# A change to a kernel

A Trainium2 kernel in raw Bass. Each change is traced through the code before it is run; then its result is given, and at the end why.

## The inputs

From the reference program:

~~~python
D_MODEL = 1024
BATCH = 1
SEQ = 256
DEPTH = 2
D_CONV = D_MODEL // 2
D_POOL = D_MODEL // 2
CONV_K = 31
POOL_WINDOWS = (2, 4, 8, 16)
N_POOL_GROUPS = len(POOL_WINDOWS)
POOL_GROUP = D_POOL // N_POOL_GROUPS
POOL_OUT_GROUP = D_MODEL // N_POOL_GROUPS
N_BRANCHES = 2
D_IN = 2 * D_CONV + D_POOL + N_BRANCHES * D_MODEL
N_EXPERT_GROUPS = 4
EXPERTS_PER_GROUP = 8
N_EXPERTS = N_EXPERT_GROUPS * EXPERTS_PER_GROUP
TOP_K = 2
D_EXPERT = D_MODEL // 4
N_MOD = 6
EPS = 1e-6
HEAD_DIM = 64
N_HEADS = D_MODEL // HEAD_DIM
SWA_Q_HEADS = N_HEADS // 2
SWA_KV_HEADS = max(1, SWA_Q_HEADS // 4)
MOBA_HEADS = N_HEADS - SWA_Q_HEADS
SWA_WIDTH = SWA_Q_HEADS * HEAD_DIM
SWA_KV_WIDTH = SWA_KV_HEADS * HEAD_DIM
MOBA_WIDTH = MOBA_HEADS * HEAD_DIM
MIX_WIDTH = SWA_WIDTH + MOBA_WIDTH
IN_COLS = SWA_WIDTH + 2 * SWA_KV_WIDTH + 3 * MOBA_WIDTH
SWA_WINDOW = 128
SWA_BLOCK = 128
MOBA_BLOCK = 256
MOBA_TOPK = 3
MOBA_Q_CHUNK = 128
T5_BUCKETS = 32
T5_MAX_DIST = 128
N_MOD_2 = 9
def setup_inputs(seed=0):
    out = dict(first_inputs(seed))
    for name, value in second_inputs(seed + 1).items():
        if name != "x":
            out[name + "_2"] = value
    return out
def setup_inputs(seed=0):
    import zlib
    import numpy as np
    out = dict(_drawn_inputs(seed))
    spreads = {}
    factors = {'conv_b': 4.547,
     'conv_ln_g': 3.743,
     'conv_ln_b': 7.085,
     'b_conv_out': 5.677,
     'b_router_group': 27.118,
     'b_router_expert': 6.597,
     'mix_b_in_2': 5.396,
     'attn_sinks_2': 4.4,
     'group_gain_2': 7.184,
     'ada_b_2': 2.836}
    for name, (base, spread) in spreads.items():
        noise = np.random.default_rng([zlib.crc32(name.encode()), seed]).standard_normal(out[name].shape)
        drawn = base * np.exp(spread * noise) if base else spread * noise
        out[name] = __import__('jax').numpy.asarray(drawn.astype(out[name].dtype))
    for name, factor in factors.items():
        out[name] = (out[name] * factor).astype(out[name].dtype)
    return out
~~~

## The kernel

This version passes the check below. Parts that the changes do not touch are left out, as marked.

~~~python
import itertools
import math
from contextlib import ExitStack
import numpy as np
import concourse.bass as bass
from concourse import mybir
F32 = mybir.dt.float32
F32R = mybir.dt.float32r
ALU = mybir.AluOpType
ACT = mybir.ActivationFunctionType
X = mybir.AxisListType.X
P = 128
T = 256
D = 1024
KD = D // P
# ... lines 16 to 28 left out
NE = GRP * EPG
NL = GRP + NE
HD = 64
NH = 16
SWA = 8
WIN = 128
BUCKETS = 32
MAX_DIST = 128
NEG = -1e30
UNITS_FF = 2816 // 256
RING = 4
BUF = 3 * KD * 256
COLS = 768
AC = COLS // P
ARENA = 10560
# ... lines 44 to 49 stand in the diff
EXPERT_1 = [16 + e for e in range(28)] + [45, 46, 48, 50]
AHEAD_1 = [44, 47, 49]
AHEAD_AT = {26: 0, 29: 1, 30: 2}
AHEAD_SUM = {28: 0, 30: 1, 31: 2}
UNITS_1 = 48
ADA_2 = [None] * AHEAD + [5 + 2 * i for i in range(9)]
FFN_2A = [3, 4] + [6 + 2 * i for i in range(9)]
MIX_2, OUT_2 = [23, 24, 25], [26, 27, 28]
AHEAD_2 = [29, 31, 32]
FFN_2B = [30] + [33 + e for e in range(10)]
UNITS_2 = 40
assert UNITS_1 % RING == 0 and UNITS_2 % RING == 0
PIECE = 1024
SPLITS = 3
PIECES_FF = 6 * UNITS_FF
# ... lines 65 to 80 left out
NAMES = ("vec_t vec ada_acc ada_sum ada_mod sq sum std rstd hn h proj ev v conv ln1 lnc lnq ln2 lnd lnr lnz lns "
         "upad pooled yb_t yb ya_t ya mix o_t xm log_t log ada_part lexp pad ht_t ht sel rank route gath_t gath "
# ... lines 83 to 86 left out
def build(nc, a, out, scratch):
    with ExitStack() as ctx:
# ... lines 89 to 92 left out
        ring = sb("ring", [P, RING, BUF])
# ... lines 94 to 102 left out
        bias = sb("bias", [P, NH, T])
        acc = sb("acc", [P, 2, COLS])
# ... lines 105 to 107 left out
        ones = sb("ones", [P, P])
# ... lines 109 to 114 left out
        cvec = sb("cvec", [P, 2 * KD])
# ... lines 116 to 122 left out
        before = sb("before", [P, P])
        ahead = sb("ahead", [P, AHEAD * AC])
# ... lines 125 to 129 left out
        ps = ctx.enter_context(nc.psum_tensor("ps", [P, 8, 512], F32))
# ... lines 131 to 188 left out
        first_in, consts, init_t, init_v, bias_w, bias_r, bias_m, out_s, out_e, fin = (
            sem(n) for n in "first_in consts init_t init_v bias_w bias_r bias_m out_s out_e fin".split())
        arrived, all_in, layer_go = sem("arrived"), sem("all_in"), sem("layer_go")
        cleared = [sem(n) for n in NAMES] + [sem(n) for n in ("act_own", "dve_own", "pool_own", "pe_own")]
        S = Named(**{n: s for n, s in zip(NAMES, cleared)})
# ... lines 194 to 208 left out
        def wait_landed(eng, blk, l, unit, extra=0, parts=(0, 1)):
            for part in parts:
                eng.wait_ge(landed[unit % RING][part], (turn(blk, l, unit) + extra + 1) * (32, 16)[part])
        def release(eng, unit, parts=(0, 1)):
            for part in parts:
                eng.sem_inc(free[unit % RING][part], 1)
        def units_in(u):
            return u - 1 if u >= AHEAD else 1
        def boundary(eng, own, n, clears=False):
            eng.drain().then_inc(arrived, 1)
            if clears:
                eng.wait_ge(arrived, (n + 1) * 4)
                eng.sem_inc(all_in, 1)
# ... lines 222 to 227 left out
        def w3(unit):
            return ring[:, unit % RING, :].rearrange("p (g k n) -> p g k n", g=3, k=KD)
        def wada(unit):
            return ring[:, unit % RING, :].rearrange("p (k n) -> p k n", k=KD)
        def wdown(unit):
            return ring[:, unit % RING, 2 * KD * 256:].rearrange("p (c n) -> p c n", c=2)
# ... lines 234 to 261 left out
        def _(sp):
            def acquire(blk, l, unit, extra=0, parts=(0, 1)):
                for part in parts:
                    sp.wait_ge(free[unit % RING][part], turn(blk, l, unit) + extra + 1)
            def send(unit, i, dst, src):
                sp.dma_start(dst, src).then_inc(landed[unit % RING][i // 2], 16)
# ... lines 268 to 270 left out
            def ada_columns(unit, w, l, cols):
                for i, (k0, k1) in enumerate(THIRDS):
                    send(unit, i, wada(unit)[:, k0:k1, :], kpn(w[bass.ds(l, 1)], cols, k0, k1))
            def ada_unit(blk, l, w, u, extra=0, col=None):
                unit = (ADA_1, ADA_2)[blk][u]
                acquire(blk, l, unit, extra)
                ada_columns(unit, w, l, slice(u * COLS, (u + 1) * COLS) if col is None else bass.ds(col, COLS))
            def ahead_unit(blk, l, u):
                unit = (AHEAD_1, AHEAD_2)[blk][u]
                cols = slice(u * COLS, (u + 1) * COLS)
                with sp.If(l < L - 1):
# ... lines 282 to 285 left out
                with sp.Else():
# ... lines 287 to 289 left out
                    else:
                        sp.sem_inc(landed[unit % RING][0], 32)
                        sp.sem_inc(landed[unit % RING][1], 16)
            def group_unit(blk, l, unit, w, groups):
                acquire(blk, l, unit)
                wl = w[bass.ds(l, 1)]
# ... lines 296 to 304 left out
            def expert_unit(blk, l, unit, e, extra=0):
                acquire(blk, l, unit, extra, (0,))
                n = KD * 256
                for g, w in enumerate((a.w_expert_gate, a.w_expert_up)):
                    send(unit, g, ring[:, unit % RING, g * n:(g + 1) * n], w[bass.ds(l, 1), bass.ds(e, 1)].rearrange(
                        "a b (p k) n -> p (a b k n)", k=KD))
                acquire(blk, l, unit, extra, (1,))
                send(unit, 2, ring[:, unit % RING, 2 * n:], a.w_expert_down[bass.ds(l, 1), bass.ds(e, 1)].rearrange(
                    "a b (p c) n -> p (a b c n)", c=2))
            def ffn_unit(l, f, unit, e, extra=0):
                acquire(1, l, unit, extra, (0,))
                for g, w in enumerate((a.ffn_w_gate_2, a.ffn_w_up_2)):
                    send(unit, g, w3(unit)[:, g], w[bass.ds(l, 1), f, :, bass.ds(e * 256, 256)].rearrange(
                        "a (k p) n -> p (a k) n", p=P))
                acquire(1, l, unit, extra, (1,))
                send(unit, 2, wdown(unit), a.ffn_w_down_2[bass.ds(l, 1), f, bass.ds(e * 256, 256), :].rearrange(
                    "a (k p) n -> p (a k) n", p=P))
            def rows_1(l):
                lc = bass.ds(l, 1)
                def rows(name, src):
                    at, n = ROWS_1[name]
                    sp.dma_start(stg[at:at + n, 0, :], src[lc, :].rearrange("a (k p) -> (a k) p", p=P)
                                 ).then_inc(rows_in, 16)
                rows("norm1", a.mixer_norm_g)
                rows("ada", a.b_ada)
                rows("conv_b", a.conv_b)
                rows("ln_g", a.conv_ln_g)
                rows("ln_b", a.conv_ln_b)
                rows("out_b", a.b_conv_out)
                rows("pool_s", a.pool_scale)
                rows("norm2", a.ffn_norm_g)
                sp.dma_start(stg[0:TAPS * KC, 1, :], a.conv_w[lc].rearrange("a j (c p) -> (a j c) p", p=P)
                             ).then_inc(rows_in, 16)
            def rows_2(l):
                lc = bass.ds(l, 1)
                def put(dst, src):
                    sp.dma_start(dst, src).then_inc(rows_in, 16)
# ... lines 342 to 352 left out
            def next_rows(blk, l):
                with sp.If(l < L - 1):
                    sp.wait_ge(rows_read, l + L * blk + 1)
                    (rows_1, rows_2)[blk](nc.s_assert_within(l + 1, 1, L - 1, skip_runtime_bounds_check_because=
                                                             "this way is taken only where l < L - 1"))
                if blk == 0:
                    with sp.Else():
                        sp.wait_ge(rows_read, L)
                        rows_2(0)
            xin = tA.rearrange("p k t -> p (k t)").rearrange("p (h d) -> p h d", h=TH)
            sp.dma_start(stg[0:8, 0, :], a.c[0].rearrange("(k p) -> k p", p=P)).then_inc(first_in, 16)
            sp.dma_start(stg[8:16, 0, :], a.c_2[0].rearrange("(k p) -> k p", p=P)).then_inc(first_in, 16)
            sp.dma_start(stg[16:24, 0, :], a.final_norm_g.rearrange("(k p) -> k p", p=P)).then_inc(first_in, 16)
            sp.dma_start(rt[0:BUCKETS, 0:NH], a.rel_bias_2).then_inc(first_in, 16)
            sp.dma_start(rt[0:BUCKETS, 16:16 + 384], a.bucket_onehot).then_inc(first_in, 16)
            sp.dma_start(gb.rearrange("p k t -> p (k t)")[0:NH, 0:384], a.mask).then_inc(first_in, 16)
            sp.dma_start(xin, a.x[0].rearrange("(h p) d -> p h d", p=P)).then_inc(first_in, 16)
# ... lines 370 to 382 stand in the diff
                lc = bass.ds(l, 1)
                sp.dma_start(wr[:, :, 0:GRP], a.w_router_group[lc].rearrange("a (k p) n -> p (a k) n", p=P)
                             ).then_inc(small[0], 16)
                sp.dma_start(wr[:, :, GRP:NL], a.w_router_expert[lc].rearrange("a (k p) n -> p (a k) n", p=P)
                             ).then_inc(small[0], 16)
                sp.dma_start(rb[:, 0:GRP], a.b_router_group[lc, :].to_broadcast([P, GRP])).then_inc(small[0], 16)
                sp.dma_start(rb[:, GRP:NL], a.b_router_expert[lc, :].to_broadcast([P, NE])).then_inc(small[0], 16)
                for u in range(1, 5):
                    group_unit(0, l, WIN_1[u], a.w_in, WIN_GROUPS[u])
                ada_unit(0, l, a.w_ada, 3)
                acquire(0, l, BRANCH_1)
                wo = ring[:, BRANCH_1 % RING, 0:4 * D].rearrange("p (k n) -> p k n", k=KC)
                for half in range(2):
                    cols = slice(half * 512, half * 512 + 512)
                    send(BRANCH_1, half, wo[:, :, cols], kpn(a.w_conv_out[lc], cols, 0, KC))
                send(BRANCH_1, 2, ring[:, BRANCH_1 % RING, 4 * D:5 * D].rearrange("p (g n) -> p g n", g=KC),
                     a.pool_w[lc].rearrange("a g p n -> p (a g) n"))
                for u in (4, 5):
                    ada_unit(0, l, a.w_ada, u)
                for j in range(2):
                    group_unit(0, l, OUT_1[j], a.w_out, [2 * j, 2 * j + 1])
                for u in (6, 7):
                    ada_unit(0, l, a.w_ada, u)
                with sp.Fori(0, NE // RING - 1) as i:
# ... lines 407 to 414 left out
            with sp.Fori(0, L) as l:
                ffn_unit(l, 0, FFN_2A[0], 0)
                ffn_unit(l, 0, FFN_2A[1], 1)
                sp.wait_ge(layer_go, l + L + 2)
                lc = bass.ds(l, 1)
                def put(dst, src):
                    sp.dma_start(dst, src).then_inc(small[1], 16)
# ... lines 422 to 427 left out
                with sp.Fori(0, 2) as i:
                    for j in range(4):
                        ada_unit(1, l, a.ada_w_2, 3 + j, i * 2, (i * 4 + 3 + j) * COLS)
                        ffn_unit(l, 0, FFN_2A[2 + j], i * 4 + 2 + j, i * 2)
                ada_unit(1, l, a.ada_w_2, 11)
# ... lines 433 to 440 left out
                for u in range(1, AHEAD):
                    ahead_unit(1, l, u)
                with sp.Fori(0, 2) as i:
# ... lines 444 to 449 left out
            sp.wait_ge(out_e, 4)
            otile = tA.rearrange("p k t -> p (k t)").rearrange("p (h d) -> p h d", h=TH)
            sp.dma_start(out[0].rearrange("(h p) d -> p h d", p=P), otile).then_inc(fin, 16)
            sp.wait_ge(fin, 16)
        @block.tensor
        def _(pe):
# ... lines 456 to 463 left out
            def sum_squares(n, parts=1, bank=2, order=range(KD)):
                for i, k in enumerate(order):
# ... lines 466 to 468 left out
                    last = mm(ps[:, bank, half * T:half * T + T], ones[:], tA[:, k, :],
                              start=(i % per == 0), stop=(i % per == per - 1))
                last.then_inc(S.sum, 1)
            def ada_sum(n, slot, bank, col=0):
                pe.wait_ge(S.ada_acc, n + 1)
                for c in range(AC):
                    last = mm(ps[:, bank, col + c:col + c + 1], acc[:, slot, c * P:(c + 1) * P], ones[:, 0:1],
                              start=True, stop=True)
                last.then_inc(S.ada_sum, 1)
            def vectors(n_a, n_b):
# ... lines 479 to 481 left out
                pe.sem_inc(rows_read, 1)
            def thrice(dst, slot, n, w, v_hi, v_lo, start, stop):
                hi, lo = (w(split_part(slot, part, n)) for part in range(2))
                mm(dst, hi, v_hi, start=start, stop=False, skip_group_check=True)
                mm(dst, hi, v_lo, start=False, stop=False, skip_group_check=True)
                return mm(dst, lo, v_hi, start=False, stop=stop, skip_group_check=True)
# ... lines 488 to 511 left out
            def free_after(s, count, unit):
                pe.wait_ge(s, count)
                release(pe, unit)
            def experts(l, nw):
# ... lines 516 to 596 left out
                for e in range(NE):
# ... lines 598 to 603 left out
                    if e == 1:
                        ada_sum(7 - AHEAD, (7 - AHEAD) % 2, 3)
                    if e in AHEAD_SUM:
                        u = AHEAD_SUM[e]
                        ada_sum(8 - AHEAD + u, (8 - AHEAD + u) % 2, 3, u * AC)
                    if e and e % EPG == 0:
                        scatter(e // EPG - 1)
                scatter(GRP - 1)
            for b in range(3):
                release(pe, b)
            pe.wait_ge(first_in, 16 * 7)
            pe.wait_ge(consts, 4)
            pe.transpose(ps[:, 4, 0:24], stg[0:24, 0, :], ident[0:24, 0:24]).then_inc(init_t, 1)
            mm(ps[0:NH, 5, 0:384], rt[0:BUCKETS, 0:NH], rt[0:BUCKETS, 16:400], start=True, stop=True
               ).then_inc(init_t, 1)
            for k in range(KD):
                for hf in range(TH):
                    at = k * T + hf * P
                    last = pe.transpose(ps[:, at // 512, at % 512:at % 512 + P],
# ... lines 623 to 629 stand in the diff
                    pe.wait_ge(bias_m, i - 3)
                mm(ps[:, 4 + i % 4, :], act[:].rearrange("p a b t -> p (a b t)")[:, 0:P],
# ... lines 632 to 639 stand in the diff
                pe.wait_ge(rows_in, (l + 1) * (16 * ROW_LOADS))
                vectors(NR_1, TAPS * KC)
                def ada_later(u):
                    pe.wait_ge(S.ada_mod, units_in(u - 1))
                    ada_sum(u - AHEAD, (u - AHEAD) % 2, 5)
                for i in range(14):
                    u, g = divmod(i, 3)
                    unit = WIN_1[u]
                    if g != 1:
                        wait_landed(pe, 0, l, unit, parts=(g // 2,))
                    if i == 13:
                        wait_landed(pe, 0, l, unit, parts=(1,))
                    if i == 4:
                        pe.wait_ge(S.v, 1)
# ... lines 654 to 670 left out
                    if g == 2 or i == 13:
                        pe.wait_ge(S.proj, i + 1)
                        release(pe, unit)
                    if i == 11:
                        for c in range(KC):
                            pe.wait_ge(S.conv, c + 1)
                            last = mm(ps[:, 6, 0:T], ones[:], cv[:, c, :], start=(c == 0), stop=(c == KC - 1))
                        last.then_inc(S.ln1, 1)
                    elif i == 12:
                        for c in range(KC):
                            pe.wait_ge(S.lnq, c + 1)
                            last = mm(ps[:, 7, 0:T], ones[:], sg[:, c, :], start=(c == 0), stop=(c == KC - 1))
# ... lines 683 to 686 left out
                pw = ring[:, BRANCH_1 % RING, 4 * D:5 * D].rearrange("p (g n) -> p g n", g=KC)
# ... lines 688 to 693 left out
                wo = ring[:, BRANCH_1 % RING, 0:4 * D].rearrange("p (k n) -> p k n", k=KC)
# ... lines 695 to 703 left out
                release(pe, BRANCH_1)
                ada_later(4)
                pe.wait_ge(S.mix, 4)
                for j in range(4):
# ... lines 708 to 714 left out
                    if j % 2:
                        pe.wait_ge(S.o_t, j + 1)
                        release(pe, unit)
# ... lines 718 to 740 left out
                mm(ps[:, 4, GRP:2 * GRP], ones[:], og[:, 0, :], start=False, stop=True)
                mm(ps[:, 4, 2 * GRP:3 * GRP], ones[:], og[:, 0, :], start=True, stop=False)
                mm(ps[:, 4, 2 * GRP:3 * GRP], ones[:], og[:, 1, :], start=False, stop=True).then_inc(S.rank, 1)
# ... lines 744 to 785 left out
            with pe.Fori(0, L) as l:
# ... lines 787 to 789 left out
                for f in range(2):
                    base, pb = UNITS_FF * f, PIECES_FF * f
                    if f:
                        ada_sum(9, 1, 3, 0)
# ... lines 794 to 803 left out
                    with pe.Fori(0, 2) as i:
                        for j in range(4):
# ... lines 806 to 808 left out
                            if f == 0:
                                pe.wait_ge(S.ada_mod, i * 4 + j + units_in(2))
                                ada_sum(i * 4 + j, j % 2, 3)
                    pe.wait_ge(S.prod, base + 10)
                    gate_up(58, pb + 58)
                    if f:
                        ada_sum(10, 0, 3, AC)
                        ada_sum(11, 1, 3, 2 * AC)
# ... lines 817 to 851 left out
                    release(pe, m0)
# ... lines 853 to 859 left out
                    release(pe, m1)
# ... lines 861 to 868 left out
                    release(pe, m2)
                    ada_sum(8, 0, 7)
# ... lines 871 to 879 left out
                    for i in range(NH + 3):
                        if i < NH:
# ... lines 882 to 887 left out
                        if 0 <= t < NH:
# ... lines 889 to 911 left out
                    for c in range(KD):
# ... lines 913 to 918 left out
                        if c in (3, 5, 7):
                            pe.wait_ge(S.mm, 9 + c + 1)
                            release(pe, unit)
# ... lines 922 to 930 left out
        def _(eng):
            own = Own(eng, act_own)
            act_ = nc.scalar.activation
            def square(k, src):
                act_(tA[:, k, :], src, ACT.Square).then_inc(S.sq, 1)
# ... lines 936 to 947 left out
            def root(n, width=D, bank=2, cols=T):
                eng.wait_ge(S.sum, n + 1)
                act_(std[:, 0:cols], ps[:, bank, 0:cols], ACT.Sqrt, bias=eps[:, 0:1], scale=1.0 / width
                     ).then_inc(S.std, 1)
            tables = itertools.count()
            def table(kind):
                n = next(tables) % 16
                act_(none[:, n:n + 1], eps[:], kind)
            def shift(p, at, mods, split=False, k0=0, k1=KD):
                if k0 == 0:
                    eng.wait_ge(S.ada_mod, units_in(mods - 1))
                for k in range(k0, k1):
                    eng.wait_ge(S.hn, KD * p + k + 1)
                    act_(hsp[:, 0, k, :] if split else h[:, k, :], h[:, k, :], ACT.Identity,
                         bias=mod[:, at + k:at + k + 1]).then_inc(S.h, 1)
            def xk(k):
                return x[:, k, :]
            def high(at, count, l, unit, n, extra=0):
# ... lines 966 to 969 left out
                act_(split_part(at % SPLITS, 0, n), piece(unit, n), ACT.Identity).then_inc(S.whi, 1)
            def gate_silu(slot, count):
                eng.wait_ge(S.wused, count)
                act_(silu[:, slot, :, :], ps[:, 0:2, 0:T], ACT.Silu).then_inc(S.sil, 1)
            def high_act(slot, count, pieces=None):
# ... lines 975 to 977 left out
                act_(asp[:, slot, 0], silu[:, slot, :, :], ACT.Identity).then_inc(S.ph, 1)
            def gather(nw):
                for w in range(nw):
                    eng.wait_ge(S.gt_t, w + 1)
                    for j in range(2):
                        act_(gselT[:, w, 2 * j:2 * j + 2, :], ps[:, 6 + j, :].rearrange("p (g t) -> p g t", g=2),
                             ACT.Identity).then_inc(S.gt, 1)
                    for k in range(KD):
                        eng.wait_ge(S.gath_t, w * KD + k + 1)
                        act_(hsg[:, 0, k, :] if nw == 1 else hg[:, w, k, :], ps[:, k % 4, :], ACT.Identity
                             ).then_inc(S.gath, 1)
            def experts(l, nw):
                def silu_slots(e):
                    eng.wait_ge(S.wused, up_piece(e, 3) + 1)
                    if nw == 1:
                        act_(silu_1[:, e % 2, :], ps[:, e % 2, 0:256], ACT.Silu).then_inc(S.sil, 1)
                        return
                    for w in range(nw):
                        last = act_(silu[:, e % 2, w, :], ps[:, w, 0:256], ACT.Silu)
                    last.then_inc(S.sil, 1)
                def high_parts(n0, n1):
                    for n in range(n0, min(n1, PIECES_1) if nw == 1 else n0):
# ... lines 1000 to 1004 left out
                        act_(high_piece(n % HIGHS, j), piece(EXPERT_1[e], j), ACT.Identity).then_inc(S.whi, 1)
                def results(e):
                    eng.wait_ge(S.wused, down_piece(e, 1) + 1)
                    for w in range(nw):
                        last = act_(yg[:, w, :].rearrange("p (n m) -> p n m", n=2), ps[:, 4 + 2 * w:6 + 2 * w, :],
                                    ACT.Identity)
                    last.then_inc(S.yg, 1)
                high_parts(0, up_piece(0, 3) + HIGHS)
                for e in range(NE):
                    done = up_piece(e, 3) + HIGHS
                    silu_slots(e)
                    high_parts(done, done + 2)
                    if e and e % EPG == 0:
                        results(e - 1)
                    high_parts(done + 2, up_piece(e + 1, 1) + HIGHS)
                    eng.wait_ge(S.at_t, e + 1)
                    if nw == 1:
                        act_(act_r[:, e % 2, 0, :], ps[:, 2, 0:2 * P], ACT.Identity).then_inc(S.at, 1)
                    else:
                        act_(actT[:, e % 2, 0:nw], ps[:, 2, 0:nw * 256].rearrange("p (w c n) -> p w c n", w=nw, c=2),
                             ACT.Identity).then_inc(S.at, 1)
                    high_parts(max(done + 2, up_piece(e + 1, 1) + HIGHS), up_piece(e + 1, 3) + HIGHS)
                results(NE - 1)
            eng.wait_ge(init_t, 1)
            act_(cvec[:], ps[:, 4, 0:16], ACT.Silu).then_inc(init_v, 1)
            eng.wait_ge(init_v, 1)
# ... lines 1031 to 1036 stand in the diff
                squares(xk)
                root(0, bank=6)
                table(ACT.Sigmoid)
                shift(0, 0, 3)
                for pair in range(2):
                    eng.wait_ge(S.proj, 2 + 2 * pair)
                    act_(sg[:, 2 * pair:2 * pair + 2, :], ps[:, 1 + 2 * pair, :].rearrange("p (c t) -> p c t", c=2),
                         ACT.Sigmoid).then_inc(S.ev, 1)
                for pair in range(2):
                    eng.wait_ge(S.proj, 5 + pair)
                    eng.wait_ge(S.upad, 1)
                    act_(upad[:, 2 * pair:2 * pair + 2, UPAD:], ps[:, pair, :].rearrange("p (c t) -> p c t", c=2),
                         ACT.Identity).then_inc(S.ev, 1)
                for i in range(6, 14):
                    eng.wait_ge(S.proj, i + 1)
                    gate, j = (ga, i - 6) if i < 10 else (gb, i - 10)
                    act_(gate[:, 2 * j:2 * j + 2, :], ps[:, i % 4, :].rearrange("p (c t) -> p c t", c=2),
                         ACT.Sigmoid).then_inc(S.ev, 1)
                    if i == 11:
                        for c in range(KC):
                            eng.wait_ge(S.lnc, c + 1)
                            act_(sg[:, c, :], cv[:, c, :], ACT.Square).then_inc(S.lnq, 1)
                        table(ACT.Sqrt)
                    elif i == 12:
                        eng.wait_ge(S.ln2, 1)
                        act_(std[:, 0:T], ps[:, 7, 0:T], ACT.Sqrt, bias=eps[:, 0:1], scale=1.0 / DC
# ... lines 1063 to 1065 left out
                for c in range(KC):
                    eng.wait_ge(S.lnz, c + 1)
                    act_(cv[:, c, :], cv[:, c, :], ACT.Silu, bias=row(vA, ROWS_1, "ln_b", c),
# ... lines 1069 to 1074 left out
                for j in range(4):
                    eng.wait_ge(S.ht_t, j + 1)
                    act_(tA.rearrange("p k t -> p (k t)")[:, j * 512:(j + 1) * 512], ps[:, j, :], ACT.Identity
                         ).then_inc(S.ht, 1)
                eng.wait_ge(S.log, 1)
                act_(rt[:, 80:88], rt[:, 72:80], ACT.Exp).then_inc(S.lexp, 1)
                eng.wait_ge(S.log, 2)
                act_(rt[:, 90:92], rt[:, 88:90], ACT.Exp).then_inc(S.lexp, 1)
# ... lines 1083 to 1099 left out
            with eng.Fori(0, L) as l:
# ... lines 1101 to 1103 left out
                for f in range(2):
# ... lines 1105 to 1166 left out
                    for n, (dst, c0, bank, name) in enumerate(tiles):
                        eng.wait_ge(S.mm, n + 1)
                        cs = range(1 if name == "k" else 2)
                        for c in cs:
                            last = act_(dst[:, c0 + c, :], ps[:, bank, c * T:(c + 1) * T], ACT.Identity,
                                        bias=row(vB, ROWS_3, name, c0 + c))
                        last.then_inc(S.qk, 1)
                    eng.wait_ge(small[1], (l + 1) * (16 * SMALL_2))
                    for i in range(NH + 3):
                        if i < NH:
                            st = stat[:, i % 4, :]
                            eng.wait_ge(S.nm, i + 1)
                            act_(pr[:, i % 4, 0:T], sc[:, i % 4, 0:T], ACT.Exp, bias=st[:, 2:3], accum_out=st[:, 4:5])
                            last = act_(pr[:, i % 4, T:384], sc[:, i % 4, T:384], ACT.Exp, bias=st[:, 3:4],
                                        accum_out=st[:, 5:6])
                            if i < SWA:
                                own(last)
                                last = act_(st[:, 6:8], st[:, 2:4], ACT.Exp, bias=sinks[:, i:i + 1])
                            last.then_inc(S.e, 1)
                        if i == NH:
                            table(ACT.Sqrt)
                        t = i - 2
                        if 0 <= t < NH:
# ... lines 1190 to 1192 left out
                            act_(pt[:, t % 2, :], ps[:, 6 + t % 2, 0:384], ACT.Identity).then_inc(S.pt, 1)
                        t = i - 3
                        if t >= 0 and t % 2:
                            eng.wait_ge(S.pv, t + 1)
                            act_(yT[:, t // 2, :], ps[:, t // 2 % 2, 0:T], ACT.Identity).then_inc(S.y, 1)
# ... lines 1198 to 1205 left out
            for j in range(4):
                eng.wait_ge(out_s, j + 1)
                act_(tA.rearrange("p k t -> p (k t)")[:, j * 512:(j + 1) * 512], ps[:, j, :], ACT.Identity
                     ).then_inc(out_e, 1)
        @block.vector
        def _(eng):
            v_ = nc.vector
            own = Own(eng, dve_own)
            def ada_unit(blk, l, unit, n, slot, cond, extra=0, k0=0, k1=KD):
                w = wada(unit)
                if k0 == 0:
                    wait_landed(eng, blk, l, unit, extra)
                    if isinstance(n, int) and n >= 2:
                        eng.wait_ge(S.ada_sum, n - 1)
                for k in range(k0, k1):
                    if k == 0:
                        last = v_.tensor_scalar(acc[:, slot, :], w[:, 0, :], cond[:, 0:1], None, ALU.mult)
                    else:
                        eng.wait_ge(S.ada_part, n * (KD - 1) + k)
                        last = v_.scalar_tensor_tensor(acc[:, slot, :], w[:, k, :], cond[:, k:k + 1],
                                                       acc[:, slot, :], ALU.mult, ALU.add)
                    last.then_inc(S.ada_part if k < KD - 1 else S.ada_acc, 1)
                if k1 == KD:
                    eng.wait_ge(S.ada_acc, n + 1)
                    release(eng, unit)
            def ada_mod(u, bias_at, bank):
                eng.wait_ge(S.ada_sum, u - AHEAD + 1)
                v_.tensor_tensor(mod[:, bass.ds(u * AC, AC)], ps[:, bank, 0:AC], vA[:, bass.ds(u * AC + bias_at, AC)],
                                 ALU.add).then_inc(S.ada_mod, 1)
            def mod_ahead(bias_at):
                n = AHEAD * AC
                v_.tensor_tensor(mod[:, 0:n], ahead[:], vA[:, bias_at:bias_at + n], ALU.add).then_inc(S.ada_mod, 1)
            def keep_ahead(n, bank):
                eng.wait_ge(S.ada_sum, n)
                v_.tensor_copy(ahead[:], ps[:, bank, 0:AHEAD * AC]).then_inc(S.ada_mod, 1)
# ... lines 1241 to 1243 left out
            def gains(scale_at, gain):
                own(v_.scalar_tensor_tensor(gs[:], mod[:, scale_at:scale_at + KD], 1.0, gain, ALU.add, ALU.mult))
            def normalize(n, k0=0, k1=KD):
# ... lines 1247 to 1249 left out
                for k in range(k0, k1):
                    v_.scalar_tensor_tensor(h[:, k, :], x[:, k, :], gs[:, k:k + 1], rstd[:, 0:T], ALU.mult, ALU.mult
                                            ).then_inc(S.hn, 1)
            def low(at, count, unit, n):
# ... lines 1254 to 1256 left out
                if n in (3, 5):
                    eng.wait_ge(S.wlo, count + 1)
                    release(eng, unit, (n // 4,))
            def product(slot, count):
                eng.wait_ge(S.sil, count)
                v_.tensor_tensor(silu[:, slot, :, :], silu[:, slot, :, :], ps[:, 0:2, T:2 * T], ALU.mult
# ... lines 1263 to 1265 left out
                v_.tensor_tensor(asp[:, slot, 1], silu[:, slot, :, :], asp[:, slot, 0].bitcast(F32), ALU.subtract
                                 ).then_inc(S.act, 1)
            def low_tokens(p, at, n, k0, k1):
                for k in range(k0, k1):
                    eng.wait_ge(S.h, KD * n + k + 1)
                    v_.scalar_tensor_tensor(hsp[:, 1, k, :], h[:, k, :], mod[:, at + k:at + k + 1],
                                            hsp[:, 0, k, :].bitcast(F32), ALU.add, ALU.subtract
                                            ).then_inc(S.hl, 1)
            def copy_vectors(n_a, n_b):
                eng.wait_ge(S.vec_t, 1)
                own(v_.tensor_copy(vA[:, 0:n_a], ps[:, 4, 0:n_a]))
                own(v_.tensor_copy(vB[:, 0:n_b], ps[:, 4, 128:128 + n_b]))
                own.wait()
            v_.memset(ones[:], 1.0).then_inc(consts, 1)
            v_.memset(eps[:], EPS).then_inc(consts, 1)
# ... lines 1281 to 1301 stand in the diff
                def ada1(u):
                    ada_unit(0, l, ADA_1[u], u - AHEAD, (u - AHEAD) % 2, cvec)
                def mod1(u):
                    ada_mod(u, ROWS_1["ada"][0], 5)
                v_.memset(vpad[:, :, 0:PAD], 0.0)
                with eng.If(l < L - 1):
                    v_.tensor_copy(cnext[:], cvec[:, 0:KD])
                with eng.Else():
                    v_.tensor_copy(cnext[:], cvec[:, KD:2 * KD])
                copy_vectors(NR_1, TAPS * KC)
                mod_ahead(ROWS_1["ada"][0])
                eng.wait_ge(S.ada_mod, units_in(2))
                gains(8, row(vA, ROWS_1, "norm1", 0, KD))
                invert(0)
                normalize(0)
                def glu(pair):
                    eng.wait_ge(S.ev, 1 + pair)
                    v_.tensor_tensor(vpad[:, 2 * pair:2 * pair + 2, PAD:], sg[:, 2 * pair:2 * pair + 2, :],
                                     ps[:, 2 * pair, :].rearrange("p (c t) -> p c t", c=2), ALU.mult
                                     ).then_inc(S.v, 1)
                    eng.wait_ge(S.v, pair + 1)
                def conv(c):
                    own(v_.tensor_scalar(cv[:, c, :], vpad[:, c, 0:T], vB[:, c:c + 1],
                                         row(vA, ROWS_1, "conv_b", c), ALU.mult, ALU.add))
                    for j in range(1, TAPS):
                        own.wait()
                        last = v_.scalar_tensor_tensor(cv[:, c, :], vpad[:, c, j:j + T],
                                                       vB[:, j * KC + c:j * KC + c + 1], cv[:, c, :],
                                                       ALU.mult, ALU.add)
# ... lines 1331 to 1339 left out
                for c in range(KC):
                    v_.scalar_tensor_tensor(cv[:, c, :], ps[:, 6, 0:T], -1.0 / DC, cv[:, c, :], ALU.mult, ALU.add
# ... lines 1342 to 1345 left out
                for c in range(KC):
                    v_.tensor_tensor(cv[:, c, :], cv[:, c, :], rstd[:, 0:T], ALU.mult).then_inc(S.lnz, 1)
                mod1(3)
                for j in range(KD):
                    eng.wait_ge(S.yb_t, j // 2 + 1)
                    v_.scalar_tensor_tensor(gb[:, j, :], ps[:, j // 2, j % 2 * T:j % 2 * T + T],
                                            row(vA, ROWS_1, "pool_s", j), gb[:, j, :], ALU.mult, ALU.mult
                                            ).then_inc(S.yb, 1)
                ada1(4)
                for j in range(KD):
                    eng.wait_ge(S.ya_t, j // 2 + 1)
                    v_.scalar_tensor_tensor(ga[:, j, :], ps[:, j // 2, j % 2 * T:j % 2 * T + T],
                                            row(vA, ROWS_1, "out_b", j), ga[:, j, :], ALU.add, ALU.mult
# ... lines 1359 to 1362 left out
                for j in range(KD):
                    eng.wait_ge(S.o_t, j // 2 + 1)
                    v_.scalar_tensor_tensor(x[:, j, :], ps[:, j // 2, j % 2 * T:j % 2 * T + T],
                                            mod[:, 16 + j:17 + j], x[:, j, :], ALU.mult, ALU.add
# ... lines 1367 to 1393 left out
                def first_of(dst, values, top, c, tmp, n):
                    own.link(v_.tensor_tensor(tmp, values, wide(top, n), ALU.is_equal))
                    for hf in range(TH):
                        own(v_.scalar_tensor_tensor(tmp[:, hf, :], tmp[:, hf, :], -64.0, iota[:, 0:n],
                                                    ALU.mult, ALU.add))
# ... lines 1399 to 1405 left out
                for hf in range(TH):
                    own(v_.tensor_tensor(lg[:, hf, :], ps[:, 4, hf * NL:(hf + 1) * NL], rb[:], ALU.add))
# ... lines 1408 to 1412 left out
                eng.sem_inc(S.sel, 1)
                for hf in range(TH):
                    for g in range(GRP):
                        own(v_.tensor_scalar(sel[:, hf, g, :], lg[:, hf, GRP + g * EPG:GRP + (g + 1) * EPG],
                                             og[:, hf, g:g + 1], None, ALU.mult))
                eng.wait_ge(S.rank, 1)
                own(v_.tensor_reduce(rt[:, 296:297], ps[:, 4, 2 * GRP:3 * GRP], X, ALU.max))
                own.link(v_.tensor_tensor(rank, ps[:, 4, 0:2 * GRP].rearrange("p (h n) -> p h n", h=TH), og, ALU.mult))
                own(v_.tensor_copy(most[0:1, 0:1], rt[0:1, 296:297]))
                own.link(v_.tensor_reduce(r1, rank, X, ALU.add))
                own.link(v_.tensor_tensor(rank, og, iota[:, 0:GRP].unsqueeze(1).to_broadcast([P, TH, GRP]), ALU.mult))
                own.link(v_.tensor_reduce(r2, rank, X, ALU.add))
                own.link(v_.scalar_tensor_tensor(r2, r2, float(P), r1, ALU.mult, ALU.add))
                for w in range(WINDOWS_MAX):
                    own.link(v_.tensor_scalar(slot[:, w, :], r1, float(P), -8192.0 if w == 0 else 8192.0,
                                              ALU.is_ge, ALU.mult))
                    own.link(v_.scalar_tensor_tensor(slot[:, w, :], r2, -float(P) * w - (8192.0 if w else 0.0),
                                                     slot[:, w, :], ALU.add, ALU.add))
# ... lines 1431 to 1434 left out
                own.link(v_.tensor_reduce(tin, sel.rearrange("p h g e -> p h e g"), X, ALU.add))
                own.link(v_.tensor_reduce(m1, tin, X, ALU.max))
                first_of(o1, tin, m1, c1, cand, EPG)
                own.link(v_.scalar_tensor_tensor(tin, o1, -3e38, tin, ALU.mult, ALU.add))
# ... lines 1439 to 1442 left out
                own.link(v_.tensor_reduce(gsum, eg.rearrange("p (h n) -> p h n", h=TH), X, ALU.add))
                own.link(v_.scalar_tensor_tensor(wa, e2, 1.0, gsum, ALU.add, ALU.mult))
                own.link(v_.reciprocal(wa, wa))
                own.link(v_.tensor_tensor(wb, wa, e2, ALU.mult))
                for hf in range(TH):
                    own.link(v_.tensor_scalar(cm8[:, hf, :], o1[:, hf, :], wa[:, hf:hf + 1], None, ALU.mult))
                    last = v_.scalar_tensor_tensor(cm8[:, hf, :], o2[:, hf, :], wb[:, hf:hf + 1], cm8[:, hf, :],
                                                   ALU.mult, ALU.add)
# ... lines 1451 to 1453 left out
                def experts(nw):
# ... lines 1455 to 1471 left out
                    def weigh(e):
# ... lines 1473 to 1475 left out
                        for w in range(nw):
                            to = act_1[:, e % 2, :] if nw == 1 else act[:, e % 2, w, :]
                            gate = silu_1[:, e % 2, :] if nw == 1 else silu[:, e % 2, w, :]
                            last = v_.scalar_tensor_tensor(to, gate, cslot[:, w, e:e + 1],
                                                           ps[:, e % 2 if nw == 1 else w, 256:512],
                                                           ALU.mult, ALU.mult)
# ... lines 1482 to 1486 left out
                    def add_group(g):
                        for p in range(4):
# ... lines 1489 to 1492 left out
                            for c in range(2):
                                k = 2 * p + c
                                last = v_.scalar_tensor_tensor(x[:, k, :], ps[:, bank, c * T:(c + 1) * T],
                                                               mod[:, 40 + k:41 + k], x[:, k, :],
                                                               ALU.mult, ALU.add)
# ... lines 1498 to 1503 left out
                    for e in range(NE):
# ... lines 1505 to 1515 left out
                        if e == 0:
                            def ada(k0, k1):
                                ada_unit(0, l, ADA_1[7], 7 - AHEAD, (7 - AHEAD) % 2, cvec, 0, k0, k1)
# ... lines 1519 to 1521 left out
                        elif e in AHEAD_AT:
                            def ada(k0, k1, u=AHEAD_AT[e], n=8 - AHEAD + AHEAD_AT[e]):
                                ada_unit(0, l, AHEAD_1[u], n, n % 2, cnext, 0, k0, k1)
# ... lines 1525 to 1538 left out
            for k in range(KD):
                v_.scalar_tensor_tensor(x[:, k, :], x[:, k, :], fvec[:, k:k + 1], rstd[:, 0:T], ALU.mult, ALU.mult)
            boundary(eng, own, L + 1, clears=True)
            with eng.Fori(0, L) as l:
                def mod2(n):
                    ada_mod(n, 0, 3)
                def post(n, j, factor, gate_at, ready=None):
                    own.link(v_.scalar_tensor_tensor(gs[:], mod[:, gate_at:gate_at + KD], factor,
                                                     vA[:, 96 + 8 * j:104 + 8 * j], ALU.mult, ALU.mult))
                    invert(n)
                    eng.wait_ge(S.rstd, n + 1)
                    for k in range(KD):
                        v_.scalar_tensor_tensor(h[:, k, :], ps[:, 4 + k // 2, k % 2 * T:k % 2 * T + T],
                                                gs[:, k:k + 1], rstd[:, 0:T], ALU.mult, ALU.mult
                                                ).then_inc(S.post, 1)
                    for k in range(POOL_ADDS, KD):
                        eng.wait_ge(S.post, KD * j + k + 1)
                        v_.tensor_tensor(x[:, k, :], x[:, k, :], h[:, k, :], ALU.add).then_inc(S.xd, 1)
                c2 = cvec[:, KD:2 * KD]
                copy_vectors(NR_2, NR_3)
                mod_ahead(0)
                for f in range(2):
# ... lines 1561 to 1563 left out
                    def ada_now(k0, k1, j=0, i=None):
                        if f == 0:
                            n, extra = (j, 0) if i is None else (i * 4 + j, i * 2)
                            ada_unit(1, l, ADA_2[AHEAD + j], n, j % 2, c2, extra, k0, k1)
                    def ada_next(u, k0, k1):
                        if f:
                            ada_unit(1, l, AHEAD_2[u], 9 + u, (9 + u) % 2, cnext, 0, k0, k1)
# ... lines 1571 to 1607 left out
                    with eng.Fori(0, 2) as i:
                        for j in range(4):
# ... lines 1610 to 1620 left out
                            if f == 0:
                                mod2(i * 4 + AHEAD + j)
# ... lines 1623 to 1631 left out
                    else:
                        ada_unit(1, l, ADA_2[11], 8, 0, c2, 0, 0, 5)
# ... lines 1634 to 1639 left out
                    ada_unit(1, l, ADA_2[11], 8, 0, c2, 0, 5, KD)
                    eng.wait_ge(small[1], (l + 1) * (16 * SMALL_2))
                    eng.wait_ge(S.qk, 3)
                    for hf in range(TH):
                        last = v_.tensor_tensor(va[:, hf, :], ps[:, 2, T + hf * P:T + (hf + 1) * P], vbias[:, 0:P],
                                                ALU.add)
                    last.then_inc(S.vv, 1)
                    for hf in range(TH):
                        eng.wait_ge(S.mm, 8 + hf)
                        v_.tensor_tensor(vb[:, hf, :], ps[:, 3 * (1 - hf), :], vbias[:, P:], ALU.add
                                         ).then_inc(S.vv, 1)
                    ada_mod(11, 0, 7)
                    for i in range(NH + 1):
                        if i < NH:
# ... lines 1654 to 1656 left out
                            own(v_.scalar_tensor_tensor(sc[:, i % 4, 0:T], bank[:, 0:T], HD ** -0.5, bias[:, i, :],
                                                        ALU.mult, ALU.add))
                            v_.scalar_tensor_tensor(sc[:, i % 4, T:384], bank[:, T:384], HD ** -0.5,
                                                    bias[:, i, P:T], ALU.mult, ALU.add).then_inc(S.sc, 1)
# ... lines 1661 to 1663 left out
                            if i < SWA:
                                last = v_.tensor_scalar(st[:, 2:4], st[:, 0:2], sinks[:, i:i + 1], -1.0,
                                                        ALU.max, ALU.mult)
                            else:
                                last = v_.tensor_scalar(st[:, 2:4], st[:, 0:2], -1.0, None, ALU.mult)
                            last.then_inc(S.nm, 1)
                        t = i - 1
                        if t >= 0:
                            st = stat[:, t % 4, :]
                            eng.wait_ge(S.e, t + 1)
                            if t < SWA:
                                own.link(v_.tensor_tensor(st[:, 4:6], st[:, 4:6], st[:, 6:8], ALU.add))
                            own.link(v_.reciprocal(st[:, 4:6], st[:, 4:6]))
                            v_.tensor_scalar(pr[:, t % 4, 0:T], pr[:, t % 4, 0:T], st[:, 4:5], None, ALU.mult)
                            v_.tensor_scalar(pr[:, t % 4, T:384], pr[:, t % 4, T:384], st[:, 5:6], None, ALU.mult
# ... lines 1679 to 1689 left out
        def _(eng):
# ... lines 1691 to 1709 left out
            with eng.Fori(0, L) as l:
# ... lines 1711 to 1730 left out
                for j in range(4):
                    eng.wait_ge(S.ya, 2 * j + 2)
                    g_.tensor_tensor(ga[:, 2 * j:2 * j + 2, :], ga[:, 2 * j:2 * j + 2, :], gb[:, 2 * j:2 * j + 2, :],
                                     ALU.add).then_inc(S.mix, 1)
# ... lines 1735 to 1744 left out
            with eng.Fori(0, L) as l:
                for n in range(3):
                    for k in range(POOL_ADDS):
                        eng.wait_ge(S.post, KD * n + k + 1)
                        g_.tensor_tensor(x[:, k, :], x[:, k, :], h[:, k, :], ALU.add).then_inc(S.xp, 1)
# ... lines 1750 to 1766 left out
def kernel(**inputs):
# ... lines 1768 to 1778 left out
    scratch = nc.dram_tensor("bias_rows", (NH, 384), F32, kind="Internal").ap()
# ... lines 1780 to 1782 left out
~~~

## The check

Each version is built for the chip and then run in the instruction-level simulator with its race detector on. The run must end, and the outputs must be finite and agree with the reference within bounds. A version can fail by a data race, a semaphore race, a deadlock, NaN or inf, wrong values, a read of memory that it has not written, or a refusal by the build. The simulator fills memory that was never written with NaN and refuses most reads of bytes that still belong to an earlier tile.

## Change 1, to the kernel above

~~~diff
--- before.py
+++ after.py
@@ -44,6 +44,7 @@
 WINDOWS_MAX = T // P
 SLOTS = GRP * P
 AHEAD = 3
+FIRST_DVE = 4
 WIN_1 = [3, 4, 5, 6, 7]
 ADA_1 = [None] * AHEAD + [8, 10, 11, 14, 15]
 BRANCH_1, OUT_1 = 9, [12, 13]
@@ -370,13 +371,8 @@
             for u in range(AHEAD):
                 acquire(0, 0, u)
                 ada_columns(u, a.w_ada, 0, slice(u * COLS, (u + 1) * COLS))
-                if u == 0:
-                    sp.wait_ge(init_t, 1)
-                    rows_1(0)
-                    sp.wait_ge(bias_r, 16)
-                    toeplitz = bass.AP(scratch.tensor, 0, [[1, P], [384, NH], [1, T]])
-                    sp.dma_start(ring[:, 3, 0:NH * T].rearrange("p (h t) -> p h t", h=NH), toeplitz
-                                 ).then_inc(bias_r, 16)
+            sp.wait_ge(init_t, 1)
+            rows_1(0)
             with sp.Fori(0, L) as l:
                 group_unit(0, l, WIN_1[0], a.w_in, WIN_GROUPS[0])
                 sp.wait_ge(layer_go, l + 1)
@@ -623,7 +619,8 @@
                                         tA.rearrange("p k t -> p (k t)")[:, hf * D + k * P:hf * D + (k + 1) * P],
                                         ident[:])
             last.then_inc(init_t, 1)
-            pe.wait_ge(init_v, 4)
+            pe.wait_ge(init_v, 3)
+            pe.wait_ge(bias_w, 1)
             pe.wait_ge(bias_r, 32)
             for i in range(NH // 2):
                 if i >= 4:
@@ -632,8 +629,21 @@
                    ring[:, 3, i * 512:(i + 1) * 512], start=True, stop=True).then_inc(init_t, 1)
             pe.wait_ge(init_t, 3 + NH // 2)
             release(pe, 3)
-            for u in range(AHEAD):
+            for u in range(AHEAD - 1):
                 ada_sum(u, u % 2, 0, u * AC)
+            u = AHEAD - 1
+            wait_landed(pe, 0, 0, u)
+            for k in range(FIRST_DVE, KD):
+                for c in range(AC):
+                    mm(ps[:, 0, u * AC + c:u * AC + c + 1], wada(u)[:, k, c * P:(c + 1) * P], cvec[:, k:k + 1],
+                       start=(k == FIRST_DVE and c == 0), stop=False, skip_group_check=True)
+            pe.wait_ge(S.ada_acc, u + 1)
+            for c in range(AC):
+                last = mm(ps[:, 0, u * AC + c:u * AC + c + 1], acc[:, u % 2, c * P:(c + 1) * P], ones[:, 0:1],
+                          start=False, stop=True, skip_group_check=True)
+            last.then_inc(S.ada_sum, 1)
+            pe.wait_ge(S.ada_sum, u + 1)
+            release(pe, u)
             boundary(pe, own, 0)
             with pe.Fori(0, L) as l:
                 sum_squares(0, bank=6)
@@ -1031,6 +1041,18 @@
             act_(fvec[:], ps[:, 4, 16:24], ACT.Identity).then_inc(init_v, 1)
             eng.wait_ge(bias_w, 1)
             eng.dma_start(scratch, ga.rearrange("p k t -> p (k t)")[0:NH, 0:384]).then_inc(bias_r, 16)
+            eng.wait_ge(bias_r, 16)
+            toeplitz = bass.AP(scratch.tensor, 0, [[1, P], [384, NH], [1, T]])
+            eng.dma_start(ring[:, 3, 0:NH * T].rearrange("p (h t) -> p h t", h=NH), toeplitz).then_inc(bias_r, 16)
+            eng.wait_ge(init_t, 3)
+            xf = x[:].rearrange("p k t -> p (k t)")
+            for j in range(4):
+                last = act_(xf[:, j * 512:(j + 1) * 512], ps[:, j, :], ACT.Identity)
+            last.then_inc(init_v, 1)
+            for i in range(NH // 2):
+                eng.wait_ge(init_t, 4 + i)
+                act_(bias[:, 2 * i:2 * i + 2, :], ps[:, 4 + i % 4, :].rearrange("p (c t) -> p c t", c=2), ACT.Identity
+                     ).then_inc(bias_m, 1)
             boundary(eng, own, 0)
             with eng.Fori(0, L) as l:
                 table(ACT.Sqrt)
@@ -1281,21 +1303,18 @@
             eng.wait_ge(init_t, 2)
             v_.tensor_tensor(ga.rearrange("p k t -> p (k t)")[0:NH, 0:384], ps[0:NH, 5, 0:384],
                              gb.rearrange("p k t -> p (k t)")[0:NH, 0:384], ALU.add).then_inc(bias_w, 1)
-            eng.wait_ge(init_t, 3)
-            xf = x[:].rearrange("p k t -> p (k t)")
             eng.wait_ge(init_v, 2)
-            for j in range(4):
-                last = v_.tensor_copy(xf[:, j * 512:(j + 1) * 512], ps[:, j, :])
-            last.then_inc(init_v, 1)
-            eng.wait_ge(bias_w, 1)
-            eng.sem_inc(init_v, 1)
-            ada_unit(0, 0, 0, 0, 0, cvec)
-            for i in range(NH // 2):
-                eng.wait_ge(init_t, 4 + i)
-                v_.tensor_copy(bias[:, 2 * i:2 * i + 2, :], ps[:, 4 + i % 4, :].rearrange("p (c t) -> p c t", c=2)
-                               ).then_inc(bias_m, 1)
-            for u in range(1, AHEAD):
+            for u in range(AHEAD - 1):
                 ada_unit(0, 0, u, u, u % 2, cvec)
+            u = AHEAD - 1
+            wait_landed(eng, 0, 0, u)
+            eng.wait_ge(S.ada_sum, u - 1)
+            v_.tensor_scalar(acc[:, u % 2, :], wada(u)[:, 0, :], cvec[:, 0:1], None, ALU.mult).then_inc(S.ada_part, 1)
+            for k in range(1, FIRST_DVE):
+                eng.wait_ge(S.ada_part, u * (KD - 1) + k)
+                last = v_.scalar_tensor_tensor(acc[:, u % 2, :], wada(u)[:, k, :], cvec[:, k:k + 1], acc[:, u % 2, :],
+                                               ALU.mult, ALU.add)
+                last.then_inc(S.ada_part if k < FIRST_DVE - 1 else S.ada_acc, 1)
             keep_ahead(AHEAD, 0)
             boundary(eng, own, 0, clears=True)
             with eng.Fori(0, L) as l:
~~~

### Trace

1. Hunks in order.
 - Constants: adds `FIRST_DVE = 4`.
 - SP: `rows_1(0)` moves after the three `ada_columns` loads and keeps `sp.wait_ge(init_t, 1)`. The toeplitz DMA into ring slot 3 leaves this queue.
 - PE, first part: `init_v, 4` becomes `init_v, 3` plus `bias_w, 1`.
 - PE, second part: `ada_sum` runs for u = 0, 1. For u = 2, k = 4..7 go straight from ring slot 2 into bank 0 columns 12..17, then the `acc` slot 0 sum follows. PE now releases slot 2.
 - ACT: takes the toeplitz DMA (`bias_r`), the copy of banks 0..3 into `x` (`init_v`), and the copy of banks 4..7 into `bias` (`bias_m`).
 - DVE: loses those copies. Unit 2 covers k = 0..3 only and does not release.

2. SP. Is `stg` overwritten too early? `rows_1(0)` writes `stg` after `init_t >= 1`, which is the increment on the transpose that reads `stg[0:24, 0, :]`. PE itself waited `first_in, 16 * 7` before that, so the first loads have landed. `acquire(0, 0, u)` for u = 0, 1, 2 is met by `for b in range(3): release(pe, b)`. SP then goes on to `group_unit` on unit 3, slot 3, which needs PE's `release(pe, 3)`. Nothing PE needs before that release comes from SP after that point: PE needs only ACT, DVE and GpSimd, plus SP's first loads.

3. Toeplitz on ACT. Is the DRAM scratch read before it is written? ACT issues the store with `bias_r` +16, then `eng.wait_ge(bias_r, 16)`, then the load with +16. The Trainium skill's page on DMA says that queue order does not order two DMAs and that the full count of 16 does. That wait supplies it. PE's `pe.wait_ge(bias_r, 32)` then covers the landing. The destination is 16 * 256 = 4096 elements of the slot's 6144, and slot 3 has no other writer before PE's `release(pe, 3)`. An ACT-queue DMA already stood here, so the engine can issue it.

4. `init_v` by value. ACT's Silu makes 1, ACT waits 1, `fvec` makes 2, and the last copy into `x` makes 3. No other printed increment remains: DVE's copy and its `sem_inc` are both gone, and `wait_ge(init_v, 4)` is gone with them. DVE waits 2, so `cvec` is written before `ada_unit` reads it. PE waits 3. All three increments come from one engine in order, so no wait can be met by a different increment.

5. The removed waits. DVE's `init_t, 3` guarded its read of banks 0..3; ACT now has `eng.wait_ge(init_t, 3)` in front of its own read. DVE's `bias_w, 1` plus `sem_inc` told PE that bank 5 had been read; PE now waits `bias_w, 1` directly. Bank 4 was read by ACT for `cvec` and `fvec`, both before `init_v` 3, so the first bias matmul at i = 0 (bank 4) and i = 1 (bank 5) both have their reader finished.

6. Bias loop. i = 0: the matmul into bank 4 makes `init_t` 4; ACT waits 4 and copies, `bias_m` 1. i = 4: PE waits `bias_m, 1` before rewriting bank 4; ACT waits 8. i = 7: PE waits `bias_m, 4`, bank 7; ACT waits 11, and PE's `init_t, 3 + NH // 2` is also 11. Could ACT still read banks 5..7 while PE goes on? PE then writes only bank 0 until `boundary`, and ACT drains before arriving. The first later use, `sum_squares(0, bank=6)`, is behind that boundary.

7. Bank 0 against ACT's `x` copy. PE's `ada_sum(0)` writes bank 0 after `init_v` 3, which sits on the fourth copy. Does that cover the first copy, whose result carries no increment? ScalarE is a strict FIFO queue per the Trainium skill's page on PSUM. The code relies on the same shape in `results`, where only `last` increments. The order is closed. `x` itself has its next readers after `boundary(eng, own, 0)`, whose `eng.drain()` comes after the write.

8. DVE unit 2 by number. Units 0 and 1 raise `S.ada_part` to 14 and `S.ada_acc` to 2. Slot 0 reuse: `eng.wait_ge(S.ada_sum, u - 1)` is 1, met by `ada_sum(0)`. The `tensor_scalar` makes `ada_part` 15; k = 1 waits 14 + 1 = 15 and makes 16; k = 2 waits 16 and makes 17; k = 3 waits 17 and increments `ada_acc` to 3. `ada_part` ends at 17, not 21. Does a later wait notice? In the layer loop `ada1(u)` passes n = `u - AHEAD` from 0, so waits restart from 1, which requires the clear at the boundary; `S` is built from `cleared` and DVE calls `boundary(..., clears=True)`. The clearing lines are left out, but counts starting again from n = 0 already need a reset.

9. PE unit 2 operands. `wait_landed(pe, 0, 0, u)` waits 32 and 16 on slot 2, both parts, so all eight k have landed. `cvec[:, k:k + 1]` was written by ACT before `init_v` 1. Output is a [128, 1] column, lhsT is a [128, 128] slice of the ring, rhs is [128, 1]: the same form as `ada_sum`, and the ring already feeds `mm` as fp32 in the bias loop.

10. Written bits. k = 4, c = 0 has start, which clears the bits of all of bank 0 and sets column 12. Do columns 0..11 suffer? Only bits are cleared, the data stays, and those sums are finished. k = 4, c = 1..5 have no start: their bits are clear, so they overwrite whatever stood there, the transposed x included. k = 5, 6, 7 add, and the last group with `acc` adds k = 0..3. At k = 7, c = 5, column 17 holds four terms, then gets the fifth. Had each c used start, the clearing would have lost the sums of other columns; `(k == FIRST_DVE and c == 0)` avoids it. `skip_group_check=True` is given throughout, as in `thrice`.

11. Arithmetic. `acc` sums w[p, k, n] * cvec[p, k] over k = 0..3 and `ones` sums over p; the direct matmul gives the same sum over p for k = 4..7. Together all eight k occur once.

12. Release of slot 2. PE waits `S.ada_acc` 3 (DVE finished its reads of k = 0..3) and `S.ada_sum` 3 (its own matmuls finished) before `release(pe, u)`. Exactly one release takes the place of the one inside `ada_unit`, so SP's count for unit 6 is unchanged. `keep_ahead(AHEAD, 0)` waits `ada_sum` 3, the final matmul, before it reads bank 0 columns 0..17.

13. Deadlock walk. DVE needs `init_t` 2 and `init_v` 2, both reached before ACT blocks on `bias_w`. ACT then needs `init_t` 3, which PE gives before it blocks on `init_v`. PE's `ada_sum(0)` needs DVE unit 0; DVE unit 2 needs `ada_sum` 1; PE's final group needs DVE unit 2. No cycle appears.

14. Weighing. No fault stands. The riskiest new access is the group of columns in bank 0 fed without start; `start=(k == FIRST_DVE and c == 0)` together with the bit rule closes it. The second is slot 2's release, closed by `pe.wait_ge(S.ada_acc, u + 1)`. Left-out lines, such as the definition of `mm` and the clear, carry the remaining doubt. The forecast is a pass.

Verdict before the run: it passes the check (chance of passing: 88 in 100).

### Result

The version passed the check. It also gave the right result on a Trainium2 chip.

## Why change 1 passed

A near version failed with a semaphore race:

~~~text
SemaphoreRace: DVE (I-9653) increments semaphore 123:init_v from 2 to 3 and is not ordered after Activation (I-7797)'s wait for it >= 1, which can be met by Activation (I-7795) (incremented it to 1) and also by this update: on hardware the wait may pass after either.
~~~

From that version to this one:

~~~diff
--- before.py
+++ after.py
@@ -620,5 +620,6 @@
                                         ident[:])
             last.then_inc(init_t, 1)
-            pe.wait_ge(init_v, 4)
+            pe.wait_ge(init_v, 3)
+            pe.wait_ge(bias_w, 1)
             pe.wait_ge(bias_r, 32)
             for i in range(NH // 2):
@@ -1303,6 +1304,4 @@
             v_.tensor_tensor(ga.rearrange("p k t -> p (k t)")[0:NH, 0:384], ps[0:NH, 5, 0:384],
                              gb.rearrange("p k t -> p (k t)")[0:NH, 0:384], ALU.add).then_inc(bias_w, 1)
-            eng.wait_ge(bias_w, 1)
-            eng.sem_inc(init_v, 1)
             eng.wait_ge(init_v, 2)
             for u in range(AHEAD - 1):
~~~

The easiest place to break was `init_v`, a count that moved between engines. Here ACT alone raises it: 1 on Silu into `cvec`, 2 on `fvec`, 3 on the last copy into `x`. Each wait (ACT for 1, DVE for 2, PE for 3) therefore has only one way to be met. The news that bank 5 has been read goes to PE through its own count, `pe.wait_ge(bias_w, 1)`.

The near version still carried that news in `init_v`: DVE ran `eng.wait_ge(bias_w, 1)` and `eng.sem_inc(init_v, 1)` before `eng.wait_ge(init_v, 2)`. Nothing ordered that increment after ACT's wait for 1, or after ACT's own increment to 1. The message says so: the wait "can be met by Activation (I-7795) (incremented it to 1) and also by this update". The rule, that a wait must not be open to an increment ordered after neither the wait nor the increments it counts, fits the message. In the kernel before the change, `eng.wait_ge(init_v, 2)` stood ahead of the increment, so ACT had already passed its wait.

The other new risk is bank 0. One start, `(k == FIRST_DVE and c == 0)`, clears the bits, and every other column's first matmul overwrites, as the skill's PSUM rules state.

The trace in hindsight. The forecast was right. Step 4 decided it: three `init_v` increments, all from ACT, with DVE's `sem_inc` gone; step 5 adds the `bias_w` wait that replaces it.

A false number, step 6: "Could ACT still read banks 5..7". At `init_t` 11 PE has waited only `bias_m` 4, so the copies for i = 4 to 7 may be pending, which is banks 4..7. The conclusion holds, since PE then writes only bank 0 until the boundary.

Step 8's reset, the landed count in step 9 and the slot count in step 12 rest on left-out lines (`boundary`'s clearing, `turn`). The clean run and the correct chip result settle those doubts for this version, with that of `mm` in step 14.

To carry over. When a semaphore's increments are moved between engines or ahead of a wait, check for every wait on it that no increment from another engine, ordered after neither the wait nor the increments it counts, can also meet it. A separate semaphore for the separate event keeps the count unambiguous, as `bias_w` does here.
